# A change to a kernel

A Trainium2 kernel in raw Bass. Each change is traced through the code before it is run; then its result is given, and at the end why.

## The inputs

From the reference program:

~~~python
D_MODEL = 1024
BATCH = 1
SEQ = 256
DEPTH = 1
ATT_Q_HEADS = 8
ATT_KV_HEADS = 2
ATT_HEAD_DIM = 64
WINDOW = 128
ATT_BLOCK = 128
GLA_HEADS = 4
GLA_DK = 64
GLA_DV = 128
GLA_GATE_RANK = 16
GLA_GATE_NORMALIZER = 16.0
GLA_CHUNK = 64
N_EXPERTS = 32
TOP_K = 4
D_EXPERT = 1024
SWIGLU_LIMIT = 7.0
SWIGLU_ALPHA = 1.702
MOE_BLOCK = 128
NORM_EPS = 1e-6
ATT_WIDTH = ATT_Q_HEADS * ATT_HEAD_DIM
ATT_KV_WIDTH = ATT_KV_HEADS * ATT_HEAD_DIM
GLA_K_WIDTH = GLA_HEADS * GLA_DK
GLA_V_WIDTH = GLA_HEADS * GLA_DV
MIX_WIDTH = ATT_WIDTH + GLA_V_WIDTH
IN_SPLITS = (ATT_WIDTH, ATT_KV_WIDTH, ATT_KV_WIDTH, GLA_K_WIDTH, GLA_K_WIDTH, GLA_V_WIDTH, GLA_V_WIDTH, GLA_GATE_RANK)
IN_WIDTH = 2 * ATT_WIDTH + 2 * ATT_KV_WIDTH + 2 * GLA_K_WIDTH + 2 * GLA_V_WIDTH + GLA_GATE_RANK - ATT_WIDTH
HEAD_DIM = 64
NSA_HEADS = 4
NSA_W = NSA_HEADS * HEAD_DIM
NSA_CMP_LEN = 32
NSA_CMP_STRIDE = 16
NSA_CMP_HIDDEN = 256
NSA_SEL_BLOCK = 64
NSA_TOPN = 16
NSA_WINDOW = 512
MOBA_HEADS = 4
BIG = 1e9
def setup_inputs(seed=0):
    out = dict(first_inputs(seed))
    for name, value in second_inputs(seed + 1).items():
        if name != "x":
            out[name + "_2"] = value
    for name, value in third_inputs(seed + 2).items():
        if name != "x":
            out[name + "_3"] = value
    return out
def setup_inputs(seed=0):
    import zlib
    import numpy as np
    out = dict(_drawn_inputs(seed))
    spreads = {}
    factors = {'g_post_mix': 2.821,
     'g_post_ffn': 5.619,
     'sinks': 3.042,
     'b_mlp1': 4.62,
     'b_mlp2': 5.574,
     'c_3': 8.0,
     'w_ada_3': 8.0,
     'b_ada_3': 8.0,
     'norm1_3': 8.0,
     'norm2_3': 8.0,
     'w_in_3': 8.0,
     'w_ret_o_3': 8.0,
     'q_norm_3': 8.0,
     'kv_norm_3': 8.0,
     'w_uq_3': 8.0,
     'w_ukv_3': 8.0,
     'w_mla_o_3': 8.0,
     'w_out_3': 8.0,
     'w_grp_3': 8.0,
     'b_grp_3': 64.0,
     'w_exp_3': 8.0,
     'b_exp_3': 64.0,
     'w1_3': 8.0,
     'w3_3': 8.0,
     'w2_3': 8.0,
     'final_norm_3': 7.933}
    for name, (base, spread) in spreads.items():
        noise = np.random.default_rng([zlib.crc32(name.encode()), seed]).standard_normal(out[name].shape)
        drawn = base * np.exp(spread * noise) if base else spread * noise
        out[name] = __import__('jax').numpy.asarray(drawn.astype(out[name].dtype))
    for name, factor in factors.items():
        out[name] = (out[name] * factor).astype(out[name].dtype)
    return out
~~~

## The kernel

This version passes the check below. Parts that the changes do not touch are left out, as marked.

~~~python
from contextlib import ExitStack
import numpy as np
import concourse.bass as bass
from concourse import mybir
F32 = mybir.dt.float32
ALU = mybir.AluOpType
ACT = mybir.ActivationFunctionType
AX = mybir.AxisListType
P = 128
S = 256
NT = S // P
D = 1024
KT = D // P
# ... lines 14 to 22 left out
SLAB = 4096
BANK = 512
# ... lines 25 to 39 left out
COUNT3 = END1
THROUGH3 = COUNT3 + 1
QUAD_OF = THROUGH3 + QUADS
WORK_COLUMNS = QUAD_OF + PASSES3 + 2
NIOTA = 96
# ... lines 45 to 53 stand in the diff
    ("u1T", [], 4), ("in3", [2] * 10, 0), ("gates3", [2] * 4, 0),
    ("retT", [], 4), ("reto", [2, 2], 0), ("cqT", [], 3), ("uq", [4, 4], 0), ("ukv", [8], 0),
    ("mlaT", [], 4), ("mlao", [3, 1], 0), ("mergeT", [], 4), ("out3", [3, 1], 0),
    ("u2T", [], 4), ("route3", [], 1), ("rank3", [], 1),
]
def product_plan():
    first, end, first_slab, release, product, slab = {}, {}, {}, [], 0, 0
# ... lines 61 to 67 left out
        end[name] = product
    return first, end, first_slab, release
def constants():
# ... lines 71 to 76 left out
    large = 16 + (np.log(nf / np.float32(16)) / np.float32(np.log(8.0)) * 16).astype(np.int32)
# ... lines 78 to 83 left out
    b = np.arange(P // PART)[None, :, None]
    i = np.arange(PART)[None, None, :]
    diag = ((s // PART == b) & (i >= s % PART)).reshape(P, P)
    same = np.concatenate([np.arange(P)[:, None] // (2 * m) == np.arange(P // (2 * m))[None, :] for m in NARROW], 1)
# ... lines 88 to 98 left out
    c = {
        "c_ident": np.eye(P), "c_flip": np.eye(P)[::-1], "c_window": window, "c_causal": causal, "c_onehot": onehot, "c_diag": diag, "c_same": same,
# ... lines 101 to 107 left out
GVSLOTS = 3
# ... lines 109 to 117 left out
def build(nc, I, out, rel_scratch):
    first, end, first_slab, release = product_plan()
    landed = landed_plan()
    with ExitStack() as ctx:
# ... lines 122 to 125 left out
        ring = sb("ring", [P, SLOTS, SLAB])
        X = sb("X", [P, NT, D])
        H = sb("H", [P, NT, D])
        HTY = sb("HTY", [P, SLAB])
        HT = HTY[:, 0:KT * S].rearrange("p (k s) -> p k s", k=KT)
        Y = HTY[:, KT * S:].rearrange("p (a d) -> p a d", a=NT)
        MOD = sb("MOD", [P, 6, D])
        spare = sb("spare", [P, GVSLOTS * D + 12 * S])
        GV = spare[:, 0:GVSLOTS * D].rearrange("p (v d) -> p v d", v=GVSLOTS)
        BD = spare[:, GVSLOTS * D:GVSLOTS * D + 8 * S].rearrange("p (g h s) -> p g h s", g=4, h=2)
        QL = spare[:, GVSLOTS * D + 8 * S:].rearrange("p (l c i) -> p l c i", l=len(WIDE), c=2)
# ... lines 137 to 141 left out
        ident = sb("ident", [P, P])
        window = sb("window", [P, S])
        causal = sb("causal", [P, S])
        diag, same = sb("diag", [P, P]), sb("same", [P, sum(P // (2 * m) for m in NARROW)])
        heads2 = sb("heads2", [P, 2])
        ones = sb("ones", [P, S])
        tri = sb("tri", [P, P])
        work = ctx.enter_context(nc.sbuf_tensor("work", [P, WORK_COLUMNS], mybir.dt.int32))
# ... lines 150 to 157 left out
        def shaped(v, shape):
            names = "abcd"[:len(shape)]
            if len(shape) == 1:
                return v
            return v.rearrange(f"p ({' '.join(names)}) -> p {' '.join(names)}",
                               **{k: s for k, s in zip(names, shape)})
        def carve(base, *shape):
            n = int(np.prod(shape))
            assert base + n <= 13312, (base, shape)
            return shaped(scr[:, base:base + n], shape)
        def borrow(base, *shape):
            n = int(np.prod(shape))
            assert D <= base and base + n <= GVSLOTS * D + 12 * S, (base, shape)
            return shaped(spare[:, base:base + n], shape)
# ... lines 172 to 176 left out
        cvec = shaped(cols[:, 0:16], (2, KT))
# ... lines 178 to 180 left out
        cmp_pe = shaped(cols[:, 32:64], (2, 16))
        csil = shaped(cols[:, 64:80], (2, KT))
# ... lines 183 to 186 left out
        att_stat = [{n: stat[:, 144 + 32 * b + 4 * i:148 + 32 * b + 4 * i]
                     for i, n in enumerate(("max", "shift", "sum", "inv", "sink"))} for b in range(2)]
# ... lines 189 to 191 left out
        product_ready, product_free = sem("product_ready"), sem("product_free")
# ... lines 193 to 195 left out
        zeros_ready, zeros_again = sem("zeros_ready"), sem("zeros_again")
# ... lines 197 to 230 left out
        lin = {n: sem("lin_" + n) for n in ("spans", "span_exp", "spans_weighed", "parts", "part_exp", "parts_weighed", "merged")}
        sS, sP, sPT = carve(6400, 4, S), carve(7424, 4, S), carve(8448, 2, 4, P)
        BIASR, BIASCR, flip = carve(6400, 8, S), carve(8448, NT, 4, NCMP), carve(8704, P)
        ada_bias = [scr[0:6 * D // P, col:col + P] for col in (6144, 5120)]
        ada_quarters = carve(6272, P), carve(5248, P)
        ada_halves = carve(6272, P), carve(6016, P)
        places = [ring[:, i, :] for i in range(SLOTS)] + [scr[:, 9216:9216 + SLAB], MOD[:, 2:6, :].rearrange("p m d -> p (m d)")]
        Q1, AV = carve(0, 4, S), carve(1024, NT, P)
        GQ, GK = carve(1280, 2, S), carve(1792, 2, S)
        GVV, GG = carve(2304, NT, BANK), carve(3328, NT, BANK)
        GA, GZ, GL, CUM = carve(4352, S), carve(4608, 2, S), carve(5120, 2, S), carve(5632, 2, S)
        XG, XS, GPT = carve(0, KT, C1), carve(256, S), carve(512, S)
        aT = carve(768, 2, P)
        m1_arrivals = [carve(1024 + SLAB * j, 2, 2 * F1) for j in range(2)]
# ... lines 245 to 254 left out
        gatesT = spare[0:E1, 4160:4416]
        b2row = spare[0:E1, 4416:5440]
        m1_slabs = [shaped(ring[:, j, :], (2, 2 * F1)) for j in range(3)] + [
            MOD[:, 1:5, :].rearrange("p (k m) d -> p k (m d)", k=2), shaped(HTY[:, :], (4, D)), carve(9216, 4, D)]
        flat_h = H.rearrange("p a d -> p (a d)")
        KL, KN = shaped(flat_h[:, 0:D], (len(WIDE), 2, P)), shaped(flat_h[:, D:2 * D], (len(NARROW), 2, S))
# ... lines 261 to 267 stand in the diff
        GN = carve(1792, NT, 12)
        KCT, BLOCKS, CHID = carve(1824, 2, S), carve(2336, 2, 16, NCMP), carve(2816, 2, 2, NCMP)
        VC = carve(2880, 64)
        CMID = carve(12032, 2, P)
        cmp_b1 = [scr[32 * (kv + 1):32 * (kv + 1) + 1, 13056:13312] for kv in range(2)]
        cw2, pww = carve(12288, 2, 2, 64), carve(12544, 2, S)
        convrow = scr[0:CONVW, 13056:13312]
        convw = carve(2944, 2, 32)
        CA, CG, CACC = carve(3520, 2, CONVW - 1 + S), carve(4096, 2, S), carve(4608, 2, S)
        CTOK, CSIL = carve(3520, NT, S), carve(4608, 2, S)
        QH, FH, IH, GH = carve(9472, 2, S), carve(9984, 2, S), carve(10496, NT, S), carve(11008, NT, S)
        HCUM, HLOG = carve(11520, 2, S), carve(4096, 2, S)
        ONSA = carve(12032, 4, 64)
        FFT = carve(0, 32, S)
        RQ, RK = carve(0, 8, S), carve(2048, 8, S)
        RV, RG = carve(4096, NT, D), carve(6144, NT, D)
        RTMP = carve(8192, 2, 4, S)
        RT = carve(8192, 4, 2, S)
        CQ, CKV, KPE = carve(10240, NT, 384), carve(11008, NT, S), carve(11520, 2, S)
        CQT, CKVT = carve(12032, 3, S), carve(12800, 2, S)
        MG1, MG2 = carve(0, NT, D), MOD[:, 0:2, :]
        QNT, QPE, KNT, VV = carve(0, 8, S), carve(2048, 2, 4, S), carve(4096, 8, S), carve(9472, NT, D)
        YM = carve(0, NT, D)
        def borrow3(base, *shape):
            return borrow(GVSLOTS * D + base, *shape)
# ... lines 293 to 308 left out
        XG3, YS3 = shaped(flat_bias[:, 0:D], (KT, SLOTS3)), flat_bias[:, D:2 * D]
        m3_slabs = [scr[:, 0:SLAB], scr[:, SLAB:2 * SLAB], scr[:, 9216:9216 + SLAB]] + [ring[:, i, :] for i in range(SLOTS)]
        m3_slabs = [shaped(v, (2, 2, 4, F3)) for v in m3_slabs[0:4]] + [shaped(v, (JOBS, D)) for v in m3_slabs[4:]]
        m3_arrivals = [shaped(v, (2, 2, 4, F3)) for v in (MOD[:, 1:5, :].rearrange("p m d -> p (m d)"), HTY)]
# ... lines 313 to 325 left out
        def bias_of(u, pair):
# ... lines 327 to 334 left out
            return m[:, k0:S].unsqueeze(1).to_broadcast([P, 2, nk])
# ... lines 336 to 351 left out
        def span_keys(i):
            m = LEVELS[i]
            if m in WIDE:
                return KL[:, i].rearrange("p c (b j) -> p c b j", j=m)
            return halves(KN[:, i - len(WIDE)], m)[0]
        def span_queries(n, i):
            m = LEVELS[i]
            v = QL[:, i] if m in WIDE else lin_tiles[n]["QN"][:, i - len(WIDE)]
# ... lines 360 to 363 left out
        def slot(s, k, n, off=0):
            return shaped(places[place(s)][:, off:off + k * n], (k, n))
# ... lines 366 to 368 left out
        def _(sp):
# ... lines 370 to 425 left out
            sp.wait_ge(product_ready, end["out1"])
# ... lines 427 to 432 left out
            sp.wait_ge(product_ready, end["route1"])
# ... lines 434 to 475 left out
            def expert_slab(q, j, dst=None, landed=None):
                dst = m3_slabs[j] if dst is None else dst
                landed = m3_landed[j] if landed is None else landed
                if j < 4:
                    k0, first_expert = 2 * BANK // 2 * (j // 2), JOBS * q + 2 * (j % 2)
                    for x, w in enumerate((w1, w3e)):
# ... lines 482 to 518 left out
        def _(pool):
# ... lines 520 to 523 left out
            def row(ap):
                return ap.partition_broadcast(P)
            def vector(v):
# ... lines 527 to 530 left out
                pool.dma_start(GV[:, v % GVSLOTS, :], row(src)).then_inc(vec_landed[v % GVSLOTS], 16)
            with nc.allow_non_contiguous_dma("short vectors"):
# ... lines 533 to 536 left out
                for i, (area, value) in enumerate(((tab[32:33, :], 1.0), (ones[:, :], 1.0), (BD[:, :, :, :], 0.0),
                                                   (KC[:, :, :], 0.0))):
                    pool.memset(area, value).then_inc(zeros_ready, 1)
                    pool.wait_ge(zeros_ready, i + 1)
# ... lines 541 to 545 left out
                const(diag[:, :], I["c_diag"])
                const(same[:, :], I["c_same"])
                const(heads2[:, :], I["c_heads2"])
                const(tri[:, :], I["c_tri"])
# ... lines 550 to 557 left out
                const(b_router, row(I["b_router"][0]))
                const(b_route3[:, 0:G3], row(I["b_grp_3"][0]))
                const(b_route3[:, G3:], row(I["b_exp_3"][0]))
                const(qn_row, row(I["q_norm_3"][0]))
                const(kvn_row, row(I["kv_norm_3"][0]))
                const(gla_norm, row(I["g_gla_norm"][0]))
                const(sinks, row(I["sinks"][0]))
                const(conv_g, row(I["conv_ln_g_2"][0]))
                const(conv_b, row(I["conv_ln_b_2"][0]))
                const(hgrn_g, row(I["hgrn_norm_g_2"][0]))
            assert n[0] == n_rel + n_consts
            pool.wait_ge(product_free, end["h1T"])
            pool.memset(KN, 0.0).then_inc(zeros_ready, 1)
            pool.wait_ge(rel_stored, 16)
            rs = rel_scratch
            pool.dma_start(BIASR, bass.AP(rs.tensor, 0, [[1, P], [BANK, 8], [1, S]])).then_inc(rel_landed, 16)
            with nc.allow_non_contiguous_dma("every sixteenth distance"):
                for t in range(NT):
                    for h in range(4):
# ... lines 577 to 582 stand in the diff
                pool.wait_ge(early_landed[j], 16 + 16)
                pool.sem_inc(moved[j], 1)
            pool.wait_ge(m1["counted"], 1)
            with pool.Fori(1, E1) as e:
                through = pool.value_load(work[0:1, bass.ds(e + (THROUGH - 1), 1)], min_val=1, max_val=PASSES)
# ... lines 588 to 620 left out
        def _(pe):
            done = [0]
            def bank():
                if done[0] >= PBANKS:
                    pe.wait_ge(product_free, done[0] - PBANKS + 1)
                return ps[:, done[0] % PBANKS, :]
            def close(mm):
                mm.then_inc(product_ready, 1)
                done[0] += 1
# ... lines 630 to 635 left out
            def turn(src, ready=None):
                for a in range(NT):
                    if ready is not None:
                        pe.wait_ge(ready, a + 1)
                    for half in range(2):
                        b = bank()
                        for k in range(4):
                            mm = pe.transpose(b[:, P * k:P * (k + 1)], src[:, a, P * (4 * half + k):P * (4 * half + k + 1)],
                                              ident[:, :])
                        close(mm)
            def tokens(rhs, width, lhs=HT, nk=KT, tiles=range(NT)):
                if width * NT <= BANK:
                    b = bank()
                    for a in range(NT):
                        mm = mm_k(b[:, a * width:(a + 1) * width], lambda k: lhs[:, k, P * a:P * (a + 1)], rhs, nk)
                    close(mm)
                else:
                    for a in tiles:
                        b = bank()
                        close(mm_k(b[:, 0:width], lambda k: lhs[:, k, P * a:P * (a + 1)], rhs, nk))
            def features(cols_of, rhs=HT, nk=KT, m=P):
                b = bank()
                for i, c in enumerate(cols_of):
# ... lines 659 to 665 left out
                close(mm)
# ... lines 667 to 685 left out
            def modulation(name, j, i):
                mod_parts(first_slab[name] + i - (4 if name == "ada1b" else 0), j, i)
                mod_spread(done[0], ada_quarters[j])
            def mod_parts(s, j, i):
                weights(s)
                w = slot(s, KT, BANK)
                b = bank()
# ... lines 693 to 697 left out
                for t in range(4):
                    mm = pe.matmul(b[32 * t:32 * (t + 1), 0:P], ident[0:n, 4 * i + t:4 * i + t + 1].to_broadcast([n, 32]), ada_bias[j],
                                   start=False, stop=True)
                close(mm)
            def mod_spread(parts, quarters):
                pe.wait_ge(product_free, parts)
                b = bank()
                for t in range(4):
                    mm = pe.matmul(b[:, P * t:P * (t + 1)], ident[:, 32 * t:32 * t + 1].to_broadcast([P, P]), quarters,
                                   start=True, stop=True)
                close(mm)
# ... lines 709 to 733 left out
            def attend(u):
# ... lines 735 to 738 left out
                for kt in range(-(-nk // P)):
                    n = min(P, nk - P * kt)
                    for h in range(4):
                        mm = pe.transpose(ps[0:n, 6 + kt, P * h:P * (h + 1)], sP[:, h, P * kt:P * kt + n], ident[:, :])
# ... lines 743 to 753 left out
            def attention(u0, u1, between=lambda i: None):
                scores(u0)
                for u in range(u0, u1):
                    if u + 1 < u1:
                        scores(u + 1)
# ... lines 759 to 765 stand in the diff
                        for i in range(PART):
                            mm = pe.matmul(b[:, 0:8 * PART].rearrange("p (t h i) -> p t h i", t=NT, h=4)[:, tile, 2 * pair:2 * pair + 2, i],
                                           LD[:, pair, i, P * tile:P * (tile + 1)], heads2[:, :], start=True, stop=True)
                close(mm)
                pe.wait_ge(lin["spans_weighed"], n + 1)
                heads = [slice(64 * h, 64 * h + 64) for h in range(2)]
                for h in range(2):
                    b = bank()
                    for j in range(len(NARROW)):
                        for tile in range(NT):
                            for pair in range(2):
                                c = (P // 2) * ((NT * j + tile) * 2 + pair)
                                mm = pe.matmul(b[:, c:c + P // 2], KN[heads[h], j, pair, P * tile:P * (tile + 1)],
                                               lin_tiles[n]["QN"][heads[h], j, pair, P // 2 * tile:P // 2 * (tile + 1)], start=True, stop=True)
                    close(mm)
                for h in range(2):
                    b = bank()
                    r = slice(64 * h, 64 * h + 1)
                    pe.matmul(b[:, :].rearrange("p (c n) -> p c n", c=2), BD[r, 0, 1 - h, 0:P], ones[r, :].unsqueeze(1).to_broadcast([1, 2, S]),
                              start=True, stop=False, skip_group_check=True)
                    for i in range(1, len(WIDE)):
                        m = WIDE[i]
                        for block in range(S // (2 * m)):
                            tile, row = divmod(2 * m * block, P)
                            for pair in range(2):
                                c = P * (2 * tile + pair) + row + m
                                mm = pe.matmul(b[row:row + m, c:c + m], KL[heads[h], i, pair, m * block:m * (block + 1)],
                                               QL[heads[h], i, pair, m * block:m * (block + 1)], start=False, stop=True, skip_group_check=True)
                    close(mm)
                for h in range(2):
                    b = bank()
                    for pair in range(2):
                        mm = pe.matmul(b[:, P * pair:P * (pair + 1)], KL[heads[h], 0, pair, :], QL[heads[h], 0, pair, :], start=True, stop=True)
                    close(mm)
            def linear_outputs(n, v, dv):
                for a in range(NT):
                    pe.wait_ge(lin["merged"], NT * n + a + 1)
                    b = bank()
                    for h in range(4):
                        for kt in range(a + 1):
                            w = AT[0][:, h, P * a:P * (a + 1)] if kt == 0 else AT[1][:, h, :]
                            mm = pe.matmul(b[:, h * dv:(h + 1) * dv], w, v[:, kt, h * dv:(h + 1) * dv], start=kt == 0, stop=kt == a)
                    close(mm)
            pe.wait_ge(first_landed, 16 * n_first)
            pe.wait_ge(cond_ready, 1)
            parts = [0] * 4
            for x in range(5):
                if x < 4:
                    mod_parts(first_slab["ada1a"] + x, 0, first_gains[x])
                    parts[x] = done[0]
                if x >= 1:
                    mod_spread(parts[x - 1], ada_halves[(x - 1) % 2])
            pe.wait_ge(rel_consts_landed, 16 * n_rel)
            pe.wait_ge(zeros_ready, 4)
            b = bank()
            close(pe.matmul(b[0:8, :], tab, onehot, start=True, stop=True))
# ... lines 822 to 845 left out
            b = bank()
# ... lines 847 to 849 left out
                mm = pe.matmul(b[:, S * c:S * (c + 1)], wgu[:, P * c:P * (c + 1)], GA[0:16, :], start=True, stop=True)
            close(mm)
            pe.wait_ge(rel_landed, 16 * (1 + 4 * NT))
            for i in range(4):
                b = bank()
# ... lines 855 to 865 stand in the diff
            turn(Y)
            pe.wait_ge(product_free, end["mix1T"])
            wide_by_tile("out1")
            turn(H, h2_ready)
            pe.wait_ge(product_free, end["h2T"])
            tokens(lambda k: wr1[:, k, :], E1)
            pe.wait_ge(m1["masked"], 1)
            b = bank()
            for a in range(NT):
                pe.matmul(b[:, E1 * a:E1 * (a + 1)], tri[:, :], MASK[:, a, :], start=True, stop=a == 0)
# ... lines 876 to 879 left out
            close(mm)
            def sum_bank(a, half):
                return ps[:, 4 + 2 * a + half, :]
            def start_sums():
                pe.wait_ge(gates_ready, 1)
                for a in range(NT):
                    mm = pe.transpose(ps[0:E1, 7, P * a:P * (a + 1)], GT[:, a, :], ident[:, :])
# ... lines 887 to 902 left out
            def turn_tokens(n):
                pe.wait_ge(m1["slots_read"], n + 1)
                for i in range(2):
                    mm = pe.transpose(ps[:, 3, P * i:P * (i + 1)], XS[:, i:S:2], ident[:, :])
                mm.then_inc(m1["turn_tokens"], 1)
            def back(n):
                pe.wait_ge(m1["pick_back"], n + 1)
                for a in range(NT):
                    mm = pe.transpose(ps[:, 2, S + P * a:S + P * (a + 1)], PICKG[:, a, :, :].rearrange("p t c -> p (t c)"),
                                      ident[:, :])
# ... lines 913 to 932 left out
            def turn_hidden(n):
                pe.wait_ge(m1["hidden"], n + 1)
                pe.wait_ge(m1["back_read"], n + 1)
                for i in range(2):
                    mm = pe.transpose(ps[:, 2, P * i:P * (i + 1)], aS[:, i:S:2], ident[:, :])
# ... lines 938 to 951 left out
            def scatter(n, last=False):
                pe.wait_ge(m1["down_read"], n + 1)
                for a in range(NT):
                    for half in range(2):
                        r = slice(2 * C1 * half, 2 * C1 * (half + 1))
# ... lines 957 to 975 left out
            pe.wait_ge(product_free, end["rank1"])
# ... lines 977 to 1219 left out
            def back(n):
                pe.wait_ge(m3["pick_back"], n + 1)
                pe.wait_ge(m3["turn_read"], n + 1)
                for a in range(NT):
                    mm = pe.transpose(ps[:, 1, S + P * a:S + P * (a + 1)], PICKG3[:, a, :], ident[:, :])
# ... lines 1225 to 1251 left out
        def _(act):
# ... lines 1253 to 1255 left out
            def step(ins):
                ins.then_inc(act_step, 1)
                steps[0] += 1
                act.wait_ge(act_step, steps[0])
            def product():
                g = done[0]
                act.wait_ge(product_ready, g + 1)
                done[0] += 1
                return ps[:, g % PBANKS, :]
            def read(dst, src, func=ACT.Copy, **kw):
                act.activation(dst, src, func, **kw).then_inc(product_free, 1)
            def two(b, n=S):
                return b[:, 0:2 * n].rearrange("p (c n) -> p c n", c=2)
# ... lines 1269 to 1296 left out
            def attention(u0, u1, between=lambda i: None):
                for u in range(u0, u1):
# ... lines 1299 to 1303 left out
                    if kind == "window":
                        act.activation(st["sink"], st["sink"], ACT.Exp)
                    for h in range(4):
                        ins = act.activation(sP[:, h, 0:nk], sS[:, h, 0:nk], ACT.Exp, bias=st["shift"][:, h:h + 1],
# ... lines 1308 to 1315 left out
                    act.activation(sPT[0:n, 0:kts, :, :].rearrange("p k h q -> p k (h q)"), ps[0:n, 6:6 + kts, :], ACT.Copy)\
                        .then_inc(att["turned_copied"], 1)
            def decays(n):
                act.wait_ge(lin["spans"], n + 1)
                act.activation(KL, KL, ACT.Exp)
                for i in range(len(WIDE), len(LEVELS)):
# ... lines 1322 to 1328 stand in the diff
                for h in range(2):
                    read(NP[:, :, h:4:2, :], product().rearrange("p (l c n) -> p l c n", l=len(NARROW) * NT, c=2))
                for h in range(2):
                    b = product()
                    act.activation(AT[0][:, h:4:2, 0:P], two(b[:, 0:S], P), ACT.Copy)
                    read(AT[1][:, h:4:2, :], two(b[:, S:2 * S], P))
                for h in range(2):
                    read(AT[0][:, h:4:2, P:S], two(product(), P))
# ... lines 1337 to 1339 left out
            def log_sigmoid_part(dst, src):
                step(act.activation(dst, src, ACT.Abs))
                step(act.activation(dst, dst, ACT.Exp, scale=-1.0))
# ... lines 1343 to 1363 left out
            read(GQ[:, :, :], two(product()), scale=0.125)
            read(GK[:, :, :], two(product()))
# ... lines 1366 to 1371 left out
            b = product()
            act.activation(GZ[:, 0, :], b[:, 0:S], ACT.Identity, bias=b_gate[:, 0:1])
            read(GZ[:, 1, :], b[:, S:2 * S], ACT.Identity, bias=b_gate[:, 1:2])
            act.wait_ge(product_free, end["gate1"])
            log_sigmoid_part(GL[:, :, :], GZ[:, :, :])
# ... lines 1377 to 1389 stand in the diff
            turned()
            wide_by_tile(H, 2)
            turned()
            read(LOGITS1[:, :, 4:], two(product(), E1))
            act.wait_ge(route_shift, 1)
            act.activation(LX[:, :, :], LX[:, :, :], ACT.Exp).then_inc(route_exp, 1)
# ... lines 1396 to 1408 left out
            def gate(n):
                act.wait_ge(m1["glu"], n + 1)
                act.activation(sig, glu, ACT.Sigmoid, scale=1.702).then_inc(m1["sig"], 1)
# ... lines 1412 to 1466 left out
            act.activation(FH[:, :, :], FH[:, :, :], ACT.Sigmoid, scale=-1.0).then_inc(keep_ready, 1)
# ... lines 1468 to 1476 left out
            def between_units(i):
                modulation(1, i)
                if i == 2:
                    decays(1)
                if i == 5:
                    linear_products(1)
# ... lines 1483 to 1546 left out
            act.activation(LE[:, :, :], LE[:, :, :], ACT.Exp).then_inc(route_exp, 1)
# ... lines 1548 to 1575 left out
            for a in range(NT):
                act.wait_ge(m3["sum"], a + 1)
                step(act.activation(Y[:, a, :].rearrange("p (c n) -> p c n", c=2), ps[:, 4 + 2 * a:6 + 2 * a, :], ACT.Square,
                                    scale=1.0 / 32.0, accum_out=var[:, a:a + 1]))
                act.activation(std[:, a:a + 1], var[:, a:a + 1], ACT.Sqrt, bias=small_eps).then_inc(out_root, 1)
        @block.vector
        def _(dve):
# ... lines 1583 to 1585 left out
            def step(ins):
                ins.then_inc(dve_step, 1)
                steps[0] += 1
                dve.wait_ge(dve_step, steps[0])
            def tell(ins, signal, value):
                ins.then_inc(signal, 1)
                dve.wait_ge(signal, value)
# ... lines 1593 to 1599 left out
            def moments(src, i):
                n = src.shape[-1]
                parts = -(-n // BANK)
                for c in range(parts):
                    step(dve.bn_stats(bnst[:, 6 * c:6 * c + 6], src[:, BANK * c:min(n, BANK * (c + 1))]))
                step(dve.bn_aggr(moment[:, 2 * i:2 * i + 2], bnst[:, 0:6 * parts]))
# ... lines 1606 to 1615 left out
            def both(v):
                return v.unsqueeze(1).to_broadcast([P, NT, v.shape[-1]])
            def gain_scale(scale):
                m = MOD[:, scale, :]
# ... lines 1620 to 1622 left out
            def rms_modulate_tile(src, shift, scale, ready, a):
                moments(src[:, a, :], a)
                inverse_roots(1, 1e-6, square=True, first=a)
                step(dve.scalar_tensor_tensor(H[:, a, :], src[:, a, :], rstd[:, a:a + 1], MOD[:, scale, :], ALU.mult, ALU.mult))
# ... lines 1627 to 1643 left out
            def center_scale(dst, src, i):
                step(dve.tensor_scalar(dst, src, moment[:, 2 * i:2 * i + 1], rstd[:, i:i + 1], ALU.subtract, ALU.mult))
            def add_layer_norm(src, ready, after=lambda a: None):
                for a in range(NT):
# ... lines 1648 to 1652 left out
                    ins = dve.scalar_tensor_tensor(X[:, a, :], X[:, a, :], moment[:, 2 * a:2 * a + 1], gain, ALU.subtract, ALU.mult)
# ... lines 1654 to 1658 left out
            def shift(u):
# ... lines 1660 to 1672 left out
                if kind == "window":
                    sink = sinks[:, 4 * grp:4 * grp + 4]
                    step(dve.tensor_tensor(st["max"], st["max"], sink, ALU.max))
                    step(dve.tensor_tensor(st["sink"], sink, st["max"], ALU.subtract))
                tell(dve.tensor_scalar(st["shift"], st["max"], FLOOR, -1.0, ALU.max, ALU.mult), att["shift"], u + 1)
            def finish(u):
# ... lines 1679 to 1694 left out
                tell(dve.tensor_tensor(ONSA if add else dst, o, st["inv"].unsqueeze(2).to_broadcast([P, 4, width]), ALU.mult),
# ... lines 1696 to 1698 left out
            def attention(u0, u1, between=lambda i: None):
                shift(u0)
                for u in range(u0, u1):
                    if u + 1 < u1:
                        shift(u + 1)
# ... lines 1704 to 1721 stand in the diff
                return x[:, pair, :].unsqueeze(1).to_broadcast([P, PART, S])
            ld4 = [LD[:, pair].rearrange("p i (g s) -> p i g s", s=PART) for pair in range(2)]
            def parts(n, cum):
# ... lines 1725 to 1737 stand in the diff
                for tile in range(NT):
                    a = AT[tile][:, :, 0:P]
                    shape = [P, 4, P // PART, PART]
                    t = tmp.rearrange("p (h g j) -> p h g j", h=4, j=PART)
                    step(dve.tensor_tensor(t, lin_tiles[n]["diag"][:, tile].unsqueeze(2).to_broadcast(shape),
                                           diag.rearrange("p (g j) -> p g j", j=PART).unsqueeze(1).to_broadcast(shape), ALU.mult))
                    ag = a.rearrange("p h (g j) -> p h g j", j=PART)
                    step(dve.tensor_tensor(ag, ag, t, ALU.add))
                    first_block = 0
                    for i, m in enumerate(NARROW):
                        blocks = P // (2 * m)
                        t = tmp[:, 0:2 * P].rearrange("p (h b j) -> p h b j", h=4, j=m)
                        step(dve.tensor_tensor(t, NP[:, NT * i + tile].rearrange("p h (b j) -> p h b j", j=m),
                                               same[:, first_block:first_block + blocks].unsqueeze(1).unsqueeze(3).to_broadcast([P, 4, blocks, m]),
                                               ALU.mult))
                        ar = a.rearrange("p h (b t j) -> p h b t j", t=2, j=m)[:, :, :, 1, :]
                        ins = dve.tensor_tensor(ar, ar, t, ALU.add)
                        step(ins) if m > PART else tell(ins, lin["merged"], NT * n + tile + 1)
                        first_block += blocks
            def head_norm(n, o, gate, width, ready):
                squares = lin_tiles[n]["squares"]
                step(dve.tensor_tensor(squares, o, o, ALU.mult))
                step(dve.tensor_reduce(var[:, 0:8], squares.rearrange("p a (h d) -> p (a h) d", h=4), AX.X, ALU.add))
# ... lines 1761 to 1765 left out
                step(dve.tensor_tensor(oh, oh, rstd[:, 0:8].rearrange("p (a h) -> p a h", a=NT).unsqueeze(3).to_broadcast([P, NT, 4, width]),
                                       ALU.mult))
                tell(dve.tensor_tensor(o, o, gate, ALU.mult), mix_ready, ready)
            def log_sigmoid_sums(n, z, part, cum, factor):
                dve.wait_ge(loglog_ready, n)
                for c in range(2):
                    ins = dve.scalar_tensor_tensor(part[:, c, :], z[:, c, :], 0.0, part[:, c, :], ALU.min, ALU.subtract)
# ... lines 1773 to 1785 left out
            for a in range(NT):
                step(dve.scalar_tensor_tensor(H[:, a, :], X[:, a, :], rstd[:, a:a + 1], MOD[:, 1, :], ALU.mult, ALU.mult))
            dve.wait_ge(product_free, end["ada1a"])
            for a in range(NT):
                tell(dve.tensor_tensor(H[:, a, :], H[:, a, :], MOD[:, 0, :], ALU.add), h1_ready, a + 1)
# ... lines 1791 to 1808 stand in the diff
            gain_gate(2)
            gain_scale(4)
            for a in range(NT):
                dve.wait_ge(product_free, end["out1"] - 2 * (NT - 1 - a))
                add_gated_norm_tile(H, 2, a)
                rms_modulate_tile(X, 3, 4, h2_ready, a)
            step(dve.memset(LOGITS1[:, :, 0:4], 1.0e30))
            dve.wait_ge(product_free, end["route1"])
# ... lines 1817 to 1821 left out
            tell(dve.tensor_tensor(LX[:, :, :], LOGITS1[:, :, 4:], TOPL[:, :, 4:5].to_broadcast([P, NT, E1]), ALU.subtract), route_shift, 1)
            def picked(n):
                shape = [P, NT, C1]
                tell(dve.tensor_tensor(PICK[:, :, :], both(iota[:, 0:C1]), rcur.unsqueeze(2).to_broadcast(shape), ALU.is_equal),
                     m1["pick"], n + 1)
            def pick(e, offset, n, astep):
                astep(dve.tensor_copy(gcur.unsqueeze(2), GT[:, :, bass.ds(e, 1)]))
                astep(dve.tensor_scalar(rcur.unsqueeze(2), EPLACE[:, :, bass.ds(e, 1)], offset, None, ALU.subtract))
                picked(n)
            def pick_back(n):
                shape = [P, NT, STRIPS1, C1]
                tell(dve.tensor_tensor(PICKG[:, :, :, :], PICK.unsqueeze(2).to_broadcast(shape),
                                       gcur.unsqueeze(2).unsqueeze(3).to_broadcast(shape), ALU.mult), m1["pick_back"], n + 1)
            far = 65536.0
            dve.wait_ge(product_free, end["rank1"])
# ... lines 1837 to 1840 left out
            step(dve.tensor_copy(rcur.unsqueeze(2), EPLACE[:, :, 0:1]))
# ... lines 1842 to 1845 left out
            step(dve.tensor_tensor(EMORE, count.unsqueeze(2).to_broadcast(shape), ESTEPS.unsqueeze(1).to_broadcast(shape), ALU.is_gt))
# ... lines 1847 to 1853 left out
            ended = through.unsqueeze(1).to_broadcast(shape)
            listed = WORK[:, OF_PASS:]
            for i in range(2):
                number = iota[:, half * i:half * (i + 1)].unsqueeze(2).to_broadcast(shape)
# ... lines 1858 to 1865 left out
            tell(dve.tensor_tensor(GT[:, :, :], GT[:, :, :], moment[:, 2:2 + NT].unsqueeze(2).to_broadcast([P, NT, E1]),
                                   ALU.mult), gates_ready, 1)
            step(dve.tensor_copy(gcur.unsqueeze(2), GT[:, :, 0:1]))
            def activation(n, astep):
                dve.wait_ge(m1["up"], n + 1)
                tell(dve.tensor_scalar(glu, ps[:, 0, 0:BANK:2], 7.0, None, ALU.min), m1["glu"], n + 1)
                tell(dve.tensor_scalar(lin1, ps[:, 0, 1:BANK:2], 7.0, -7.0, ALU.min, ALU.max), m1["up_read"], n + 1)
                dve.wait_ge(m1["sig"], n + 1)
                astep(dve.tensor_tensor(sig, sig, glu, ALU.mult))
                tell(dve.scalar_tensor_tensor(aS, lin1, 1.0, sig, ALU.add, ALU.mult), m1["hidden"], n + 1)
            step(dve.tensor_tensor(START1, through, EPASS, ALU.subtract))
            step(dve.scalar_tensor_tensor(EPLACE, START1.unsqueeze(1).to_broadcast([P, NT, E1]), float(C1), EPLACE, ALU.mult, ALU.add))
# ... lines 1878 to 1904 left out
            for kv in range(2):
                for r in range(2):
                    for jh in range(2):
                        hs = slice(64 * r, 64 * r + 64)
                        ins = dve.tensor_tensor(
                            BLOCKS[hs, kv, 8 * jh:8 * jh + 8, :], kct[hs, kv, :, jh:jh + NCMP, r],
                            cmp_pe[hs, kv, 8 * jh:8 * jh + 8].unsqueeze(2).to_broadcast([64, 8, NCMP]), ALU.add)
# ... lines 1912 to 1979 left out
            for h in range(2):
                hs = slice(64 * h, 64 * h + 64)
# ... lines 1982 to 2146 left out
~~~

## The check

Each version is built for the chip and then run in the instruction-level simulator with its race detector on. The run must end, and the outputs must be finite and agree with the reference within bounds. A version can fail by a data race, a semaphore race, a deadlock, NaN or inf, wrong values, a read of memory that it has not written, or a refusal by the build. The simulator fills memory that was never written with NaN and refuses most reads of bytes that still belong to an earlier tile.

## Change 1, to the kernel above

~~~diff
--- before.py
+++ after.py
@@ -45,9 +45,11 @@
 PART = 4
 WIDE, NARROW = (128, 64, 32, 16), (8, 4)
 LEVELS = WIDE + NARROW
+CENTERED = 32
+LEVELS_OF = (WIDE[:3], LEVELS)
 STAGES = [
     ("ada1a", [2] * 4, 0), ("rel", [], 1), ("h1T", [], 4), ("in1", [2, 3, 2, 2, 2], 0), ("gate1", [], 1), ("flip", [], 5),
-    ("ada1b", [2] * 6, 7), ("ada1c", [2] * 2, 2), ("mix1T", [], 4), ("out1", [3, 1], 0), ("h2T", [], 4), ("route1", [], 1), ("rank1", [], 1),
+    ("ada1b", [2] * 4, 4), ("ada1c", [2] * 4, 2), ("mix1T", [], 4), ("out1", [3, 1], 0), ("h2T", [], 4), ("route1", [], 1), ("rank1", [], 1),
     ("x1T", [], 4), ("convw", [], 1), ("in2", [4, 3, 2, 2, 2, 2], 0), ("cmp2", [1, 1], 3), ("ada3", [2] * 6, 7), ("ada3b", [2] * 2, 3),
     ("ada3c", [2] * 3, 1), ("ada3d", [2], 0), ("pw2", [], 1), ("mix2T", [], 4), ("out2", [3, 1], 0), ("y2T", [], 4), ("ff1", [2] * 8, 0),
     ("ff2", [1] * 8, 0),
@@ -261,7 +263,9 @@
         LD = shaped(HTY[:, 0:8 * S], (2, PART, S))
         AT = shaped(flat_h[:, D:2 * D], (4, S)), shaped(HTY[:, D:D + 4 * P], (4, P))
         NP = shaped(HTY[:, 0:D], (len(NARROW) * NT, 4, P // 2))
-        lin_tiles = [{"QN": carve(10496, 2, 2, P), "tmp": carve(11008, 4 * P), "squares": carve(11520, NT, BANK), "diag": carve(12544, NT, 4, PART)},
+        QB, KB, INCL = carve(10496, 2, S), shaped(HTY[:, D + 4 * P:2 * D], (2, S)), carve(11008, P).bitcast(mybir.dt.int32)
+        NB = shaped(HTY[:, 0:D], (2, NT, 2, P))
+        lin_tiles = [{"squares": carve(11520, NT, BANK)},
                      {"QN": carve(5376, 2, 2, P), "tmp": carve(5888, 4 * P), "squares": carve(5888, NT, S), "diag": carve(3008, NT, 4, PART)}]
         Q2, QM = carve(0, 2, S), carve(512, 2, S)
         VS, VW, VM = carve(1024, NT, 64), carve(1152, NT, 64), carve(1280, NT, S)
@@ -577,6 +581,8 @@
                         pool.dma_start(BIASCR[:, t, h, :], bass.AP(rs.tensor, 159 - P * t + BANK * h, [[1, P], [16, NCMP]]))\
                             .then_inc(rel_landed, 16)
             vector(3)
+            pool.wait_ge(product_free, end["in1"])
+            pool.memset(AT[1], 0.0).then_inc(zeros_ready, 1)
             pool.wait_ge(h2_ready, NT)
             pool.dma_start(b2row, I["b_mlp2"][0]).then_inc(moe1_params_landed, 16)
             for j in range(2):
@@ -759,7 +765,7 @@
                     between(u - u0)
                     attend(u)
             def linear_products(n):
-                pe.wait_ge(lin["parts_weighed"], n + 1)
+                pe.wait_ge(lin["parts_weighed"], 1)
                 b = bank()
                 for tile in range(NT):
                     for pair in range(2):
@@ -855,11 +861,33 @@
                 close(pe.matmul(b, flip, BIASR[:, 2 * i:2 * i + 2, :], start=True, stop=True))
             b = bank()
             close(pe.matmul(b[:, 0:NT * 4 * NCMP], flip, BIASCR, start=True, stop=True))
+            def centered_products():
+                pe.wait_ge(lin["spans_weighed"], 1)
+                for h in range(2):
+                    hs = slice(64 * h, 64 * h + 64)
+                    b = bank()
+                    for tile in range(NT):
+                        for pair in range(2):
+                            c, t = P * (2 * tile + pair), slice(P * tile, P * (tile + 1))
+                            mm = pe.matmul(b[:, c:c + P], KB[hs, pair, t], QB[hs, pair, t], start=True, stop=True)
+                            for i in range(1, len(LEVELS_OF[0])):
+                                m = LEVELS_OF[0][i]
+                                for row in range(0, P, 2 * m):
+                                    n = m * (P * tile + row) // (2 * m)
+                                    mm = pe.matmul(b[row:row + m, c + row + m:c + row + 2 * m], KL[hs, i, pair, n:n + m],
+                                                   QL[hs, i, pair, n:n + m], start=True, stop=True)
+                    close(mm)
+                for h in range(2):
+                    hs = slice(64 * h, 64 * h + 64)
+                    b = bank()
+                    for pair in range(2):
+                        mm = pe.matmul(b[:, P * pair:P * (pair + 1)], KL[hs, 0, pair, :], QL[hs, 0, pair, :], start=True, stop=True)
+                    close(mm)
             def rest_of_modulation(i):
+                if i == 2:
+                    centered_products()
                 for x in range(2):
                     modulation("ada1b", 0, 4 + 2 * i + x)
-                if i == 2:
-                    linear_products(0)
             attention(0, n_window, rest_of_modulation)
             linear_outputs(0, GVV, P)
             pe.wait_ge(mix_ready, 1)
@@ -1322,7 +1350,7 @@
                     act.activation(span_keys(i), span_keys(i), ACT.Exp)
                 act.activation(QL, QL, ACT.Exp)
                 act.activation(lin_tiles[n]["QN"], lin_tiles[n]["QN"], ACT.Exp).then_inc(lin["span_exp"], 1)
-                act.wait_ge(lin["parts"], n + 1)
+                act.wait_ge(lin["parts"], 1)
                 act.activation(LD, LD, ACT.Exp).then_inc(lin["part_exp"], 1)
             def linear_products(n):
                 read(lin_tiles[n]["diag"].rearrange("p t h i -> p (t h i)"), product()[:, 0:8 * PART])
@@ -1377,13 +1405,24 @@
             for i in range(4):
                 read(BIAS[:, 2 * i:2 * i + 2, :], two(product()))
             read(BIASC[:, :, :, :].rearrange("p t h n -> p (t h n)"), product()[:, 0:NT * 4 * NCMP])
+            def centered_decays():
+                act.wait_ge(lin["spans"], 1)
+                act.activation(KL[:, 0:3], KL[:, 0:3], ACT.Exp)
+                act.activation(QL[:, 0:3], QL[:, 0:3], ACT.Exp)
+                act.activation(KB, QB, ACT.Exp, scale=-1.0)
+                act.activation(QB, QB, ACT.Exp).then_inc(lin["span_exp"], 1)
+            def centered_products():
+                for h in range(2):
+                    read(NB[:, h], product().rearrange("p (t c n) -> p t c n", t=NT, c=2))
+                for h in range(2):
+                    read(AT[0][:, h:4:2, P:S], two(product(), P))
             def rest_of_modulation(i):
+                if i == 1:
+                    centered_decays()
+                if i == 2:
+                    centered_products()
                 modulation(0, 4 + 2 * i)
                 modulation(0, 5 + 2 * i)
-                if i == 1:
-                    decays(0)
-                if i == 2:
-                    linear_products(0)
             attention(0, n_window, rest_of_modulation)
             linear_outputs(Y[:, :, BANK:], P)
             root(8)
@@ -1704,18 +1743,22 @@
                     between(u - u0)
                     finish(u)
             def spans(n, cum):
-                for i, m in enumerate(LEVELS):
+                for i, m in enumerate(LEVELS_OF[n]):
                     left, right = halves(cum, m)
                     last = left[:, :, :, m - 1:m].to_broadcast([P, 2, S // (2 * m), m])
                     step(dve.tensor_tensor(span_keys(i), last, left, ALU.subtract))
                     ins = dve.tensor_tensor(span_queries(n, i), right, last, ALU.subtract)
-                    step(ins) if m > PART else tell(ins, lin["spans"], n + 1)
+                    step(ins) if m != LEVELS_OF[n][-1] else tell(ins, lin["spans"], n + 1)
             def weigh_spans(n, q, k):
                 dve.wait_ge(lin["span_exp"], n + 1)
-                for i, m in enumerate(LEVELS):
+                for i, m in enumerate(LEVELS_OF[n]):
                     step(dve.tensor_tensor(span_keys(i), span_keys(i), halves(k, m)[0], ALU.mult))
                     ins = dve.tensor_tensor(span_queries(n, i), span_queries(n, i), halves(q, m)[1], ALU.mult)
-                    step(ins) if m > PART else tell(ins, lin["spans_weighed"], n + 1)
+                    step(ins) if n == 0 or m > PART else tell(ins, lin["spans_weighed"], n + 1)
+            def weigh_centered():
+                weigh_spans(0, GQ, GK)
+                step(dve.tensor_tensor(KB, KB, GK, ALU.mult))
+                tell(dve.tensor_tensor(QB, QB, GQ, ALU.mult), lin["spans_weighed"], 1)
             def later(x, pair):
                 return x[:, pair, :].rearrange("p (g i) -> p i g", i=PART).unsqueeze(3).to_broadcast([P, PART, S // PART, PART])
             def earlier(x, pair):
@@ -1725,13 +1768,13 @@
                 for pair in range(2):
                     step(dve.tensor_tensor(ld4[pair], later(cum, pair), earlier(cum, pair).rearrange("p i (g s) -> p i g s", s=PART),
                                            ALU.subtract))
-                tell(dve.tensor_scalar(LD, LD, 0.0, None, ALU.min), lin["parts"], n + 1)
+                tell(dve.tensor_scalar(LD, LD, 0.0, None, ALU.min), lin["parts"], 1)
             def weigh_parts(n, q, k):
-                dve.wait_ge(lin["part_exp"], n + 1)
+                dve.wait_ge(lin["part_exp"], 1)
                 for pair in range(2):
                     step(dve.tensor_tensor(ld4[pair], ld4[pair], later(q, pair), ALU.mult))
                     ins = dve.tensor_tensor(LD[:, pair], LD[:, pair], earlier(k, pair), ALU.mult)
-                    step(ins) if pair == 0 else tell(ins, lin["parts_weighed"], n + 1)
+                    step(ins) if pair == 0 else tell(ins, lin["parts_weighed"], 1)
             def merge(n, products):
                 dve.wait_ge(product_free, products)
                 tmp = lin_tiles[n]["tmp"]
@@ -1791,18 +1834,28 @@
             dve.wait_ge(consts_landed, 16 * n_consts)
             dve.wait_ge(zeros_ready, 5)
             log_sigmoid_sums(1, GZ, GL[:, :, :], CUM, 1.0 / 16.0)
+            def centered(x):
+                return x.rearrange("p c (b j) -> p c b j", j=CENTERED)
+            def merge_centered():
+                dve.wait_ge(product_free, end["ada1b"])
+                dve.wait_ge(zeros_ready, 6)
+                shape = [P, 2, 2, P]
+                for tile in range(NT):
+                    a = AT[tile][:, :, 0:P].rearrange("p (c h) n -> p h c n", h=2)
+                    tell(dve.copy_predicated(a, INCL.unsqueeze(1).unsqueeze(1).to_broadcast(shape), NB[:, :, tile]), lin["merged"], tile + 1)
             def between_windows(i):
                 if i == 0:
+                    middle = centered(CUM)[:, :, :, CENTERED // 2 - 1:CENTERED // 2].to_broadcast([P, 2, S // CENTERED, CENTERED])
+                    step(dve.tensor_tensor(centered(QB), centered(CUM), middle, ALU.subtract))
                     spans(0, CUM)
-                    parts(0, CUM)
+                    step(dve.tensor_tensor(INCL, tri[:, :], ident[:, :], ALU.add))
                 if i == 1:
+                    weigh_centered()
+                if i == 2:
                     gh = GG.rearrange("p a (h d) -> p a h d", h=4)
                     step(dve.tensor_tensor(gh, gh, gla_norm.unsqueeze(1).unsqueeze(1).to_broadcast([P, NT, 4, P]), ALU.mult))
-                if i == 2:
-                    weigh_parts(0, GQ, GK)
-                    weigh_spans(0, GQ, GK)
                 if i == 3:
-                    merge(0, end["ada1b"])
+                    merge_centered()
             attention(0, n_window, between_windows)
             dve.wait_ge(product_free, end["ada1c"])
             head_norm(0, Y[:, :, BANK:], GG[:, :, :], P, 1)
~~~

### Trace

1. The diff, in order.
   - Constants: `CENTERED`, `LEVELS_OF`; `ada1b` becomes 4 slabs + 4 products, `ada1c` 4 slabs + 2.
   - Tiles: `QB` scr 10496–11007, `INCL` scr 11008–11135, `KB` HTY 1536–2047, `NB` HTY 0–1023; `lin_tiles[0]` keeps `squares`.
   - Pool: memset of `AT[1]` (HTY 1024–1535), `zeros_ready` to 6.
   - PE: `centered_products` at i == 2 before modulation; `parts_weighed` awaited at 1.
   - ACT: `centered_decays` at i == 1, `centered_products` at i == 2; `parts` awaited at 1.
   - DVE: levels by n, `weigh_centered`, part semaphores at 1, `merge_centered`, reordered work in `between_windows`.

2. Product counts. PE at i = 0 and 1 runs two modulations each, two closes apiece: 8 products. At i = 2 `centered_products` closes 2 + 2 = 4, which gives 12 = `[2] * 4, 4`. Then i = 2 and 3 give 8, and `linear_outputs` gives 2: `[2] * 4, 2`. The slab total stays 8, and `first_slab["ada1b"] + i - 4` spans offsets 0 to 7 contiguously. ACT takes 2 `NB` products and 2 `AT[0]` products at i == 2, also before its modulations. Both engines number banks alike.

3. Semaphore values. `spans`: n = 0 tells at m = 32, value 1; n = 1 tells at m = 4, value 2. `span_exp`: 1, then 2 through `decays(1)`. `spans_weighed`: `weigh_spans(0)` only steps, the `QB` multiply tells 1, and n = 1 tells 2. `parts`, `part_exp` and `parts_weighed` now occur only for n = 1, with increments and waits all at 1. `merged`: 1 and 2 from `merge_centered`, then 3 and 4. No unmatched count remains.

4. Does the interleaving deadlock? DVE i = 0 sends `spans`; ACT i = 1 waits for it and sends `span_exp`; DVE i = 1 waits for that and sends `spans_weighed`; PE i = 2 waits for it; ACT i = 2 drains four products; DVE i = 3 waits on `end["ada1b"]`. Each wait points to an earlier unit. DVE calls `shift(2)` before its i = 1 hook, and PE calls `scores(2)` before its own i = 1 hook, so neither is held up by the new waits. The chain is acyclic.

5. Who zeroes the unselected entries of `AT`? `AT[0]` is `flat_h[:, D:2 * D]`, 1024 columns, exactly the bytes of `KN`, whose memset on Pool brings `zeros_ready` to 5. With `LEVELS_OF[0] = (128, 64, 32)`, `span_keys` picks `KL` only, so those zeros survive. ACT writes only columns P:S of each head. `AT[1]` is zeroed by the new memset. DVE waits for 6 before merging. Both dst areas are written before the predicated copy.

6. Does the `AT[1]` memset hit live bytes? It covers k = 4 and 5 of `HT`, which `in1` reads. `pool.wait_ge(product_free, end["in1"])` follows ACT's evacuation of the last such product. The gate product reads `GA`, not `HT`. PE reads `AT[1]` only after `merged`. Could the wait on 5 be met by the sixth increment? Both come from Pool, the second issued after the in1 wait, and the first before it. DVE's wait of 5 is for `KN`; both the order in the Pool stream and the final wait of 6 keep the values monotone. Pool reaches the memset past `vector(3)`, whose wait lies in left-out lines; the slot it replaces is vector 0. The printed lines show no use of that vector deferred past the merge.

7. Overlaps in scratch. `QB` uses the former `QN` range at the same unit, i = 0. `INCL` sits in the former `tmp`, but is written at i = 0 instead of i = 3. The alternate place is scr 9216–13311, one slab that already had to be dead for the old `QN` write at i = 0. `squares` starts at 11520, clear of 11136. `NB`, `AT[1]` and `KB` tile HTY 0–2047 without overlap, and `Y` starts at 2048. ACT writes `KB` and `NB` after it has drained in1.

8. ACT neighbours: `KB` from `QB` with scale −1, then `QB` in place. The second writes what the first read. The second reads no result of the first, and no wait stands between the two. The signalled last activation follows the `KL` and `QL` ones, and DVE waits on it before multiplying. The DVE multiplications of `KB` and `QB` are ordered by `step` and `tell`.

9. PE algebra and PSUM. For tile 1, pair 1, c = 384: the base product writes `b[:, 384:512]`. m = 64, row 0: n = 64, output `b[0:64, 448:512]`. m = 32, rows 0 and 64: n = 64 and 96, outputs `b[0:32, 416:448]` and `b[64:96, 480:512]`. Key blocks 0–1 against query blocks 2–3, 0 against 1 and 2 against 3 are all replaced; own-block entries keep exp(cum_q − mid)·exp(mid − cum_k), the right decay. The 128 level goes to `AT[0][.., P:S]`. Does a later `start=True` damage finished regions? The Trainium skill page on PSUM says it clears bits, not data, and nothing accumulates here. One bank uses a single `hs`, hence one row range, and the TensorE page gives in-order matmul completion. Output starts 0 and 64 are quadrant starts.

10. Can the split exponent overflow? At most 16 steps separate a token from the middle, each log-sigmoid divided by 16, so the exponent is about the mean log-sigmoid. An overflow of one exponent alone needs a mean near 88. Gates of moderate size stay finite, and off-block values in the noncausal half are dropped by predication.

11. Mask and copy. `tri` has key by row, token by column as `lhsT` for ranks; with `ident` added the mask is nonzero for q ≥ k, whether `tri` is strict or not. `consts_landed` is awaited earlier. Output dtype is int32, a proper predicate. Shapes: dst [128, 2(h), 2(c), 128], mask broadcast to the same, `NB[:, :, tile]` the same; head = 2c + h matches `h:4:2`. All are SBUF starting at partition 0, with three free dims.

12. Moved work. The `GG` scaling goes from i = 1 to i = 2, still before `head_norm`. `GQ` and `GK` are read at i = 1, after `span_exp` from ACT, which wrote them earlier in its stream. `gain_gate(2)` still follows `end["ada1c"]`, which now covers the later modulations.

13. Forecast: counts, values and orders agree. The riskiest new access is the predicated copy into `AT[1]`, closed by `dve.wait_ge(zeros_ready, 6)` with the Pool wait on `end["in1"]`. What remains is the left-out body of `vector` and any hidden wait on `end["ada1b"]`. A pass is expected.

Verdict before the run: it passes the check (chance of passing: 80 in 100).

### Result

The version passed the check. It also gave the right result on a Trainium2 chip.

## Why change 1 passed

A near version failed with a data race:

~~~text
RaceCondition: Single-core race (core 0)
WRITE(ring) without proper synchronization with prior op WRITE(ring) that updates slab_landed2 to 64, but this WRITE only waited on slab_landed2 >= 48. Both are SDMA packets (numbered per (queue, engine) ring, over the whole run, in the order their producers registered them): prior is packets on HWDGE queue of SP (qSPDynamicHW) engines 0,1,2,3,4,5,6,7,8,9,10,11,12,13,14,15 (#18 on engine 0); current is packets on HWDGE queue of SP (qSPDynamicHW) engines 0,1,2,3,4,5,6,7,8,9,10,11,12,13,14,15 (#21 on engine 0): same ring (engine 0), but no packet from #18 up to (not including) #21 carries DMB or [cut]
[cut]
~~~

From that version to this one:

~~~diff
--- before.py
+++ after.py
@@ -50,5 +50,5 @@
 STAGES = [
     ("ada1a", [2] * 4, 0), ("rel", [], 1), ("h1T", [], 4), ("in1", [2, 3, 2, 2, 2], 0), ("gate1", [], 1), ("flip", [], 5),
-    ("ada1b", [2] * 6, 4), ("ada1c", [2] * 2, 2), ("mix1T", [], 4), ("out1", [3, 1], 0), ("h2T", [], 4), ("route1", [], 1), ("rank1", [], 1),
+    ("ada1b", [2] * 4, 4), ("ada1c", [2] * 4, 2), ("mix1T", [], 4), ("out1", [3, 1], 0), ("h2T", [], 4), ("route1", [], 1), ("rank1", [], 1),
     ("x1T", [], 4), ("convw", [], 1), ("in2", [4, 3, 2, 2, 2, 2], 0), ("cmp2", [1, 1], 3), ("ada3", [2] * 6, 7), ("ada3b", [2] * 2, 3),
     ("ada3c", [2] * 3, 1), ("ada3d", [2], 0), ("pw2", [], 1), ("mix2T", [], 4), ("out2", [3, 1], 0), ("y2T", [], 4), ("ff1", [2] * 8, 0),
@@ -1838,5 +1838,5 @@
                 return x.rearrange("p c (b j) -> p c b j", j=CENTERED)
             def merge_centered():
-                dve.wait_ge(product_free, end["ada1b"] - 4)
+                dve.wait_ge(product_free, end["ada1b"])
                 dve.wait_ge(zeros_ready, 6)
                 shape = [P, 2, 2, P]
~~~

The easiest place to break was the `STAGES` row. `centered_products()` now runs at `i == 2` before the two `modulation` calls. From the start of `ada1b`, products 1 to 8 use its first four slabs, products 9 to 12 are the four centered closes, and the fifth slab serves products 13 and 14. `("ada1b", [2] * 4, 4), ("ada1c", [2] * 4, 2)` says exactly this.

The near version's `("ada1b", [2] * 6, 4), ("ada1c", [2] * 2, 2)` has the same 8 slabs and 22 products, but puts the four extras after six slabs. Its fifth and sixth slabs would count as used at products 10 and 12, although their modulations are products 13 to 16, and PE reads the two slabs in products 13 and 15. SP could then refill a ring place before PE had waited for the slab in it. The message fits: a `WRITE(ring)` waited on `slab_landed2 >= 48` while the prior write brings 64. Which slab it names is likely one of these two. The bodies of `product_plan` and the SP stream are left out.

The merge wait is the same number in both: 16 - 4 = 12. The rule comes from the message and the code: a release count must cover the slab's last reader, and so its landing. The DMA page adds that two DMAs through one engine are not ordered.

The trace in hindsight. The forecast was right. Step 2 decided it: it counted 8 slab products and then 4 centered ones for `[2] * 4, 4`, and 8 slab products and then 2 for `[2] * 4, 2`. It used the order only to match totals and bank numbers, and did not follow it to the slab release on SP, which the near version got wrong; equal totals alone would have passed that version too. One sentence of step 4 is false: not each wait points to an earlier unit, since DVE at i = 1 waits for `span_exp` from ACT's i = 1 hook, and ACT at i = 2 reads products that PE closes at i = 2. The chain is still acyclic, as the run confirms. Step 6 rested on the left-out body of `vector`, and step 10 on gates of moderate size. The result settles the doubts of step 13 about `vector` and hidden waits on `end["ada1b"]` for this run, and finiteness for these inputs only.

To carry over. When extra products move among slab-fed products, recount each slab's last product in issue order against the plan that releases its place, beyond the stage totals.
